# A change to a kernel

A Trainium2 kernel in Tile. Each change is traced through the code before it is run; then its result is given, and at the end why.

## The inputs

From the reference program:

~~~python
D_MODEL = 1024
BATCH = 1
SEQ = 512
DEPTH = 1
D_MIX = D_MODEL
ATTN_WIDTH = D_MIX // 2
N_DIFF_HEADS = 4
DIFF_HEAD_DIM = ATTN_WIDTH // (2 * N_DIFF_HEADS)
DIFF_V_DIM = 2 * DIFF_HEAD_DIM
ATTN_QK = N_DIFF_HEADS * 2 * DIFF_HEAD_DIM
POOL_WIDTH = D_MIX - ATTN_WIDTH
POOL_WINDOWS = (2, 4, 8, 16)
N_POOL_GROUPS = len(POOL_WINDOWS)
POOL_GROUP_DIM = POOL_WIDTH // N_POOL_GROUPS
D_IN_PROJ = 2 * ATTN_QK + ATTN_WIDTH + POOL_WIDTH
ROPE_THETA = 500000.0
ROPE_DIM = DIFF_HEAD_DIM // 4
Q_BLOCK = 128
N_EXPERTS = 32
TOP_K = 4
D_EXPERT = D_MODEL
SWIGLU_LIMIT = 7.0
SWIGLU_ALPHA = 1.702
MOE_BLOCK = 128
PLE_DIM = 256
EPS = 1e-6
kernel_name = "hybrid_diffattn_pool_moe_ple"
~~~

The reference program's inputs, by name, type and shape:

~~~text
x: float32 [1, 512, 1024]
p: float32 [1, 1, 512, 256]
positions: int32 [1, 512]
attn_norm: float32 [1, 1024]
w_in: float32 [1, 1024, 2048]
q_norm: float32 [1, 64]
k_norm: float32 [1, 64]
lam_q1: float32 [1, 64]
lam_k1: float32 [1, 64]
lam_q2: float32 [1, 64]
lam_k2: float32 [1, 64]
subln: float32 [1, 128]
w_pool: float32 [1, 4, 128, 128]
pool_scale: float32 [1, 512]
w_out: float32 [1, 1024, 1024]
ffn_norm: float32 [1, 1024]
w_router: float32 [1, 1024, 32]
b_router: float32 [1, 32]
w_gate: float32 [1, 32, 1024, 1024]
b_gate: float32 [1, 32, 1024]
w_up: float32 [1, 32, 1024, 1024]
b_up: float32 [1, 32, 1024]
w_down: float32 [1, 32, 1024, 1024]
b_down: float32 [1, 32, 1024]
ple_gate_norm: float32 [1, 1024]
w_ple_gate: float32 [1, 1024, 1024]
w_ple_proj: float32 [1, 256, 1024]
ple_post_norm: float32 [1, 1024]
~~~

## The kernel

This version passes the check below. Parts that the changes do not touch are left out, as marked.

~~~python
import math
from collections import deque
from contextlib import ExitStack
import numpy as np
import concourse.bass as bass
import concourse.tile as tile
from concourse import mybir
from concourse._compat import with_exitstack
F32 = mybir.dt.float32
F32R = mybir.dt.float32r
BF = mybir.dt.bfloat16
I32 = mybir.dt.int32
U32 = mybir.dt.uint32
AF = mybir.ActivationFunctionType
ALU = mybir.AluOpType
AX = mybir.AxisListType
P = 128
T = 512
# ... lines 19 to 25 stand in the diff
EPS = 1e-6
LAMBDA_INIT = 0.2
# ... lines 28 to 34 stand in the diff
NEG = -1.0e30
DUMMY = T
PRM = {}
CST = {}
def _fields(table, sizes):
    at = 0
    for name, n in sizes:
        table[name] = (at, n)
        at += n
    return at
NPRM = _fields(PRM, [("attn_norm", 8), ("qcol", 1), ("kcol", 1), ("q16", 16), ("k16", 16), ("lam", 256),
                     ("subln", 1), ("pscale", 4), ("ffn", 8), ("ple_gate", 8), ("b_router", NE),
                     ("w_router", 8 * NE)])
NCST = _fields(CST, [("ident", P), ("mask", P), ("before", P), ("slot1", C), ("iota", NE), ("freq", 8),
                     ("tok", 1), ("dummy", 1), ("pick", NE)])
@with_exitstack
def hybrid_layer(ctx: ExitStack, tc: tile.TileContext, x, xT, pT, pos, prm, cst, band, w_in, w_pool, w_out,
                 ffn_norm, ple_post_norm, w_gate, b_gate, w_up, b_up, w_down, b_down, w_ple_gate, w_ple_proj,
                 out):
    nc = tc.nc
    V, S, G, PE = nc.vector, nc.scalar, nc.gpsimd, nc.tensor
    keep = ctx.enter_context(tc.tile_pool(name="keep", bufs=1))
    dram = ctx.enter_context(tc.tile_pool(name="dram", bufs=1, space=bass.MemoryType.DRAM))
    psum = ctx.enter_context(tc.tile_pool(name="psum", bufs=1, space=bass.MemoryType.PSUM))
    ctx.enter_context(tc.manual_schedule())
    acc = dram.tile([T + C, D], F32, name="acc")
    table = dram.tile([T, D], F32, name="table")
    ring = keep.tile([P, NS, 2048], F32, name="ring")
    hi = keep.tile([P, NHL, D], F32R, name="hi")
    lo = keep.tile([P, NHL, D], F32R, name="lo")
    psA, psB, psC, psD = (psum.tile([P, 2, 512], F32, name=f"ps{n}") for n in "ABCD")
    prm_t = keep.tile([P, NPRM], F32, name="prm_t")
    cst_t = keep.tile([P, NCST], F32, name="cst_t")
    def par(name):
        at, n = PRM[name]
        return prm_t[:, at:at + n]
    def con(name):
        at, n = CST[name]
        return cst_t[:, at:at + n]
    free = deque(range(NS))
    def take():
        return free.popleft()
    def f32(ap):
        return ap.bitcast(F32)
# ... lines 79 to 82 left out
    def pump():
        while free and pending:
            slot = take()
            src, cell = pending.popleft()
# ... lines 87 to 89 left out
    def give(*slots):
        free.extend(slots)
        pump()
    def stream(src):
        cell = []
        pending.append((src, cell))
        return cell
    hl_next = [0]
    def split(cell, m, gain=None, to=None):
        slot = cell[0]
        if to is None:
            n = hl_next[0] % NHL
            hl_next[0] += 1
            h, l = hi[:, n, :], lo[:, n, :]
        else:
            h, l = to
        w = ring[:, slot, m * D:(m + 1) * D]
        if gain is None:
            S.activation(h, w, AF.Copy)
            V.tensor_sub(l, w, f32(h))
        else:
            S.activation(h, w, AF.Copy, scale=gain)
            V.scalar_tensor_tensor(l, w, gain, f32(h), op0=ALU.mult, op1=ALU.subtract)
        if m == 1:
            give(slot)
        return h, l
    def three(out_ap, xh, xl, wh, wl, first, last):
        PE.matmul(out_ap, xh, wh, start=first, stop=False, skip_group_check=True)
        PE.matmul(out_ap, xh, wl, start=False, stop=False, skip_group_check=True)
# ... lines 119 to 133 stand in the diff
        G.tensor_tensor(out=dst, in0=dst, in1=half[:, :n], op=ALU.pow)
    w_in_v = w_in.rearrange("(kt p) c -> p kt c", p=P)
    w_out_v = w_out.rearrange("(kt p) c -> p kt c", p=P)
    x_v = x.rearrange("(tt p) c -> p tt c", p=P)
    pro = ExitStack()
    pp = pro.enter_context(tc.tile_pool(name="pro", bufs=1))
    bigh = pp.tile([P, 4096], F32R, name="bigh")
    bigl = pp.tile([P, 4096], F32R, name="bigl")
    pos_t = pp.tile([P, NT], I32, name="pos_t")
    ffn_b = pp.tile([P, D], F32, name="ffn_b")
    nc.scalar.dma_start(prm_t, prm)
    nc.scalar.dma_start(cst_t, cst)
    nc.scalar.dma_start(pos_t, pos)
    V.memset(half, -0.5)
    es, onrm = [], []
    e_slot = slot_tile(es)
    e_buf = e_slot.rearrange("p (n k) -> p n k", n=4)
# ... lines 151 to 158 stand in the diff
    before = pp.tile([P, P], BF, name="before")
    ones = pp.tile([P, P], BF, name="ones")
# ... lines 161 to 178 stand in the diff
    ang = pp.tile([P, 6, NT, 8], F32, name="ang")
    cosv, sinv = ang[:, 4], ang[:, 5]
    posf = pp.tile([P, NT], F32, name="posf")
    qcol = pp.tile([P, 2], F32, name="qcol")
    wr = pp.tile([P, 8, NE], F32, name="wr")
    def angles():
        V.tensor_copy(posf, pos_t)
        base, red, tmp, k = ang[:, 0], ang[:, 1], ang[:, 2], ang[:, 3]
        for tt in range(NT):
# ... lines 188 to 195 stand in the diff
            V.tensor_scalar(k, base, 1.0 / two_pi, shift, op0=ALU.mult, op1=ALU.add)
            V.tensor_scalar(k, k, magic, None, op0=ALU.add)
            V.tensor_scalar(k, k, magic, None, op0=ALU.subtract)
            kf, rf = k.rearrange("p a b -> p (a b)"), red.rearrange("p a b -> p (a b)")
            bf = base.rearrange("p a b -> p (a b)")
            V.scalar_tensor_tensor(rf, kf, -c1, bf, op0=ALU.mult, op1=ALU.add)
            V.scalar_tensor_tensor(rf, kf, -c2, rf, op0=ALU.mult, op1=ALU.add)
            V.scalar_tensor_tensor(rf, kf, -c3, rf, op0=ALU.mult, op1=ALU.add)
            if shift:
                V.tensor_scalar(red, red, math.pi / 2, None, op0=ALU.add)
            V.tensor_scalar(red, red, 3.1415925, -3.1415925, op0=ALU.min, op1=ALU.max)
            S.activation(dst, red, AF.Sin)
    def small_params():
        V.tensor_copy(qcol[:, 0:1], par("qcol"))
        V.tensor_copy(qcol[:, 1:2], par("kcol"))
        for s in (0, 64):
            V.memset(qcol[s:s + 16, :], 1.0)
        V.tensor_mul(wr, par("w_router").rearrange("p (a b) -> p a b", a=8),
# ... lines 214 to 221 left out
    neg_lam = lam[:, 5:6]
# ... lines 223 to 225 left out
    def x_rms():
        for tt in range(NT):
            for hf in range(2):
                S.activation(sq, xrow(tt)[:, hf * 512:(hf + 1) * 512], AF.Square,
                             accum_out=rr[:, hf, tt:tt + 1])
        V.tensor_add(ssx, rr[:, 0, :], rr[:, 1, :])
        rsqrt(rr[:, 0, :], ssx, 1.0 / D)
        V.tensor_mul(rr[:, 1, :], rr[:, 0, :], rr[:, 0, :])
    banks = {0: (psA, psB), 1: (psC, psD), 2: (psA, psB), 3: (psC, psD)}
    def block(b):
        ps = banks[b]
        for c in range(4):
            i = 4 * b + c
            while len(ready) < min(16, i + NHL):
                n = len(ready)
                ready.append(split(wc[n // 2], n % 2))
            h, l = (t.rearrange("p (kt n) -> p kt n", kt=2) for t in ready[i])
            for k2 in range(2):
                kt = 2 * c + k2
                for tt in range(NT):
                    s = slice(tt * P, (tt + 1) * P)
                    three(ps[tt // 2][:, tt % 2, :], xh[:, kt, s], xl[:, kt, s], h[:, k2, :], l[:, k2, :],
# ... lines 248 to 254 stand in the diff
        for tt in range(NT):
            S.activation(sq, ps[tt // 2][:, tt % 2, :], AF.Square)
            V.tensor_reduce(f4[:, tt, :], sq.rearrange("p (a b) -> p a b", b=HD), axis=AX.X, op=ALU.add)
        V.tensor_mul(f4, f4, rr[:, 1, :, None].to_broadcast([P, NT, 8]))
        rsqrt(f, f, 1.0 / HD)
        V.tensor_mul(f4, f4, rr[:, 0, :, None].to_broadcast([P, NT, 8]))
        d = dst.rearrange("p (t a b) -> p t a b", t=NT, b=HD)
        for tt in range(NT):
# ... lines 263 to 288 stand in the diff
    nc.gpsimd.dma_start(acc[T:T + C, :], zero[:C, :D])
    give(zero_s[0])
# ... lines 291 to 301 stand in the diff
    for tt in range(NT):
        S.activation(v_t[:, tt, :], banks[2][tt // 2][:, tt % 2, :], AF.Copy, scale=rr[:, 0, tt:tt + 1])
    block(3)
    nc.gpsimd.dma_start(ffn_b, ffn_norm.partition_broadcast(P))
    u_t = slot_tile(us).rearrange("p (t c) -> p t c", t=NT)
    for tt in range(NT):
        V.tensor_scalar(u_t[:, tt, :], banks[3][tt // 2][:, tt % 2, :], rr[:, 0, tt:tt + 1], None, op0=ALU.mult)
    bps, pooled_s, ws = [], [], []
    bp = slot_tile(bps)
# ... lines 311 to 313 left out
    wp_t = bp[:, 1536:].rearrange("p (g d) -> p g d", g=4)
    qTs, kTs = [], []
    qT = slot_tile(qTs).rearrange("p (h t) -> p h t", h=NH)
    kT = slot_tile(kTs).rearrange("p (h t) -> p h t", h=NH)
    def rows(w, j):
        return w[256 * j:256 * (j + 1), :].rearrange("(q m) c -> q (m c)", m=2)
# ... lines 320 to 345 stand in the diff
    pump()
    cs = []
    for _ in range(2):
        n = hl_next[0] % NHL
        hl_next[0] += 1
        cs.append([t[:, n, :].rearrange("p (g t) -> p g t", g=2) for t in (hi, lo)])
    def pool_a(g):
        bank = psD[:, g % 2, :]
        for tt in range(NT):
            o = bank[:, tt * P:(tt + 1) * P]
            c = slice(g * P, (g + 1) * P)
            PE.matmul(o, u_t[:, tt, c], band_t[:, (4 + g) if tt else g, :], start=True, stop=tt == 0,
                      skip_group_check=True)
            if tt:
                PE.matmul(o, u_t[:, tt - 1, c], band_t[:, 8 + g, :], start=False, stop=True, skip_group_check=True)
        S.activation(pooled[:, g, :], bank, AF.Copy)
    def pool_b(g):
        bank = psD[:, g % 2, :]
        PE.matmul(bank, wp_t[:, g, :], pooled[:, g, :], start=True, stop=True)
        sc = par("pscale")[:, g:g + 1]
        h, l = (t[:, g % 2, :] for t in cs[g // 2])
# ... lines 367 to 429 stand in the diff
    mask = pp.tile([P, NE], F32, name="mask")
    maskb = pp.tile([P, NE], BF, name="maskb")
    macc = pp.tile([P, NE], BF, name="macc")
    v8 = pp.tile([P, 8], F32, name="v8")
    i8 = pp.tile([P, 8], U32, name="i8")
    i8f = pp.tile([P, 8], F32, name="i8f")
    parts = pp.tile([P, NE, 6], BF, name="parts")
    rest = pp.tile([P, NE], F32, name="rest")
    onehot = ring[:, pooled_s[0], :NE * C // 2].bitcast(BF).rearrange("p (a b) -> p a b", a=NE)
    lists = pp.tile([C, NE, 6], F32, name="lists")
    hts = []
    V.memset(macc, 0.0)
# ... lines 442 to 453 stand in the diff
            PE.transpose(bank[:, h * P:(h + 1) * P], on_t[:, h * P:(h + 1) * P], ident)
        th, tl = oth.rearrange("p a b -> p (a b)"), otl.rearrange("p a b -> p (a b)")
# ... lines 456 to 462 stand in the diff
        for hf in range(2):
# ... lines 464 to 480 stand in the diff
        for kt in range(8):
            PE.matmul(lp, hT[:, kt * P:(kt + 1) * P], wr[:, kt, :], start=kt == 0, stop=kt == 7)
        V.scalar_tensor_tensor(lg, lp, h2[:, 3:4], par("b_router"), op0=ALU.mult, op1=ALU.add)
        V.max(out=v8, in_=lg)
        V.max_index(out=i8, in_max=v8, in_values=lg)
        V.tensor_copy(i8f, i8)
        V.tensor_scalar(h2[:, 4:5], v8[:, 0:1], -1.0, None, op0=ALU.mult)
        S.activation(ex, lg, AF.Exp, bias=h2[:, 4:5], scale=1.0)
        V.tensor_scalar(mask, con("iota"), i8f[:, 0:1], None, op0=ALU.is_equal)
        for k in range(1, 4):
            V.scalar_tensor_tensor(mask, con("iota"), i8f[:, k:k + 1], mask, op0=ALU.is_equal, op1=ALU.add)
        V.tensor_copy(maskb, mask)
        V.tensor_mul(ex, ex, mask)
        V.tensor_reduce(h2[:, 5:6], ex, axis=AX.X, op=ALU.add)
        V.reciprocal(h2[:, 6:7], h2[:, 5:6])
        V.tensor_scalar(gate_tok[:, qt, :], ex, h2[:, 6:7], None, op0=ALU.mult)
        gt = gate_tok[:, qt, :]
        V.memset(parts[:, :, 1], float(qt * P))
        V.tensor_copy(parts[:, :, 3], gt)
        V.tensor_sub(rest, gt, parts[:, :, 3])
        V.tensor_copy(parts[:, :, 4], rest)
        V.tensor_sub(rest, rest, parts[:, :, 4])
        V.tensor_copy(parts[:, :, 5], rest)
    def f6(qt):
        pr = psC[:, 0, 64:64 + NE]
        PE.matmul(pr, before, maskb, start=True, stop=False)
# ... lines 507 to 592 stand in the diff
            PE.transpose(psD[:, kt // 4, (kt % 4) * C:(kt % 4 + 1) * C], src[:, 256 * j + m:256 * (j + 1):2],
                         ident[:C, :C])
        v = psD[:, :, :4 * C]
        h2d = dh.rearrange("p (a b) c -> p a (b c)", a=2)
        l2d = dl.rearrange("p (a b) c -> p a (b c)", a=2)
# ... lines 598 to 605 stand in the diff
        for lhs, w, last in ((th, h, False), (th, l, False), (tl, h, kt == 7)):
            for nn in range(2):
                s = slice(nn * 512, (nn + 1) * 512)
                PE.matmul(ps[:C, nn, :], lhs[:, kt, :], w[:, s], start=False, stop=last, skip_group_check=True)
    def flat(ps):
        return ps[:C].rearrange("p a b -> p (a b)")
    def clip_gate():
        V.tensor_scalar(gc, flat(psA), LIMIT, None, op0=ALU.min)
    def sig_gate():
        S.activation(sg, gc, AF.Sigmoid, scale=ALPHA)
# ... lines 616 to 631 stand in the diff
    for i in range(len(steps) + 4):
        while i < len(steps) and len(ready) < NHL and i + len(ready) < len(steps):
            _, _, kt, cell = steps[i + len(ready)]
            ready.append(split(cell, kt % 2))
        for fn in later.pop(i, ()):
            fn()
        if i >= len(steps):
            continue
        k, e, kt, _ = steps[i]
        hl = ready.popleft()
        def then(n, fn, i=i):
# ... lines 643 to 650 stand in the diff
                then(1, clip_gate)
# ... lines 652 to 673 stand in the diff
    ovi = sp.tile([P, 8], U32, name="ovi")
    ovf = sp.tile([P, 8], F32, name="ovf")
    one = sp.tile([P, NE], F32, name="one")
    tmp = sp.tile([P, NT, NE], F32, name="tmp")
    col = sp.tile([P, 4, NT], F32, name="col")
    oh = sp.tile([P, NT, C], F32, name="oh")
# ... lines 680 to 687 stand in the diff
    V.memset(val[:, :, 1], 1.0)
    count = nc.values_load(extra[0:1, 0:1], min_val=0, max_val=T * 4 // C)
    with tc.For_i(0, count):
        V.max(out=ov8, in_=left)
        V.max_index(out=ovi, in_max=ov8, in_values=left)
# ... lines 693 to 698 stand in the diff
        V.tensor_reduce(col[:, 0, :], tmp, axis=AX.X, op=ALU.add)
        V.tensor_mul(tmp, gate_tok, ob)
        V.tensor_reduce(val[:, :, 2], tmp, axis=AX.X, op=ALU.add)
        V.tensor_mul(tmp[:, 0, :], done, one)
        V.tensor_reduce(col[:, 1, 0:1], tmp[:, 0, :], axis=AX.X, op=ALU.add)
        V.tensor_scalar(col[:, 2, :], col[:, 0, :], col[:, 1, 0:1], None, op0=ALU.subtract)
        V.scalar_tensor_tensor(done, one, float(C), done, op0=ALU.mult, op1=ALU.add)
        V.scalar_tensor_tensor(left, one, -float(C), left, op0=ALU.mult, op1=ALU.add)
        for tt in range(NT):
            V.tensor_scalar(oh[:, tt, :], con("slot1"), col[:, 2, tt:tt + 1], None, op0=ALU.is_equal)
        for tt in range(NT):
            PE.matmul(psD[:C, 0, 0:3], oh[:, tt, :], val[:, tt, :], start=tt == 0, stop=tt == NT - 1)
        V.tensor_copy(ol[:, 0:3], psD[:C, 0, 0:3])
# ... lines 712 to 732 stand in the diff
                V.tensor_sub(lo[:, n, :], raw, f32(hi[:, n, :]))
                chunk_mm(ps, th, tl, (hi[:, n, :], lo[:, n, :]), kt)
            if m == 0:
                clip_gate()
                sig_gate()
            if m == 1:
                after_up()
                turn(uc, hth, htl)
        after_down(ol[:, 2:3], oi[:, 0:1])
# ... lines 742 to 744 left out
    pc = stream(w_ple_proj.rearrange("(q m) c -> q (m c)", m=2))
    gcell = [stream(rows(w_ple_gate, j)) for j in range(4)]
    post = take()
    ptc = stream(pT)
    pump()
    nc.scalar.dma_start(ring[:, post, :D], ple_post_norm.partition_broadcast(P))
# ... lines 751 to 768 left out
    for tt in range(NT):
        ps = (psA, psB, psC, psD)[tt]
        for nn in range(2):
# ... lines 772 to 775 left out
        S.activation(tsq, whole(ps), AF.Square, accum_out=es2[:, tt:tt + 1])
        V.tensor_scalar(es2[:, 4 + tt:5 + tt], es2[:, tt:tt + 1], 1.0 / D, EPS, op0=ALU.mult, op1=ALU.add)
        G.tensor_tensor(out=es2[:, 4 + tt:5 + tt], in0=es2[:, 4 + tt:5 + tt], in1=half[:, 0:1], op=ALU.pow)
# ... lines 779 to 782 left out
    for kt in range(8):
        g1 = par("ple_gate")[:, kt:kt + 1]
        to = None if kt < NHL else (w3h[:, kt - NHL, :], w3l[:, kt - NHL, :])
# ... lines 786 to 789 left out
    for tt in range(NT):
        nc.sync.dma_start(h_row(tt), acc[tt * P:(tt + 1) * P, :])
    for tt in range(NT):
        h = h_row(tt)
        S.activation(tsq, h, AF.Square, accum_out=es2[:, 8 + tt:9 + tt])
        V.tensor_scalar(es2[:, 12 + tt:13 + tt], es2[:, 8 + tt:9 + tt], 1.0 / D, EPS, op0=ALU.mult, op1=ALU.add)
        G.tensor_tensor(out=es2[:, 12 + tt:13 + tt], in0=es2[:, 12 + tt:13 + tt], in1=half[:, 0:1], op=ALU.pow)
        tp = (psC, psD)[tt % 2]
        for kt in range(8):
# ... lines 799 to 803 left out
        ps = (psA, psB)[tt % 2]
        for kt in range(8):
# ... lines 806 to 809 left out
        S.activation(tsq, whole(ps), AF.Sigmoid, scale=es2[:, 12 + tt:13 + tt])
# ... lines 811 to 814 left out
def _constants():
    f = np.float32
    c = np.zeros((P, NCST), f)
    def put(name, a):
        at, n = CST[name]
# ... lines 820 to 839 left out
def kernel(**inputs):
# ... lines 841 to 843 left out
    L = {k: (v if k == "x" else v[0]) for k, v in a.items() if k not in ("x", "positions", "p")}
    x = a["x"][0]
    prm = np.zeros((P, NPRM), np.float32)
    def put(name, v):
        at, n = PRM[name]
# ... lines 849 to 887 left out
~~~

## The check

Each version is built for the chip and then run in the instruction-level simulator with its race detector on. The run must end, and the outputs must be finite and agree with the reference within bounds. A version can fail by a data race, a semaphore race, a deadlock, NaN or inf, wrong values, a read of memory that it has not written, or a refusal by the build. The simulator fills memory that was never written with NaN and refuses most reads of bytes that still belong to an earlier tile. Tile gives a tile its slot at its first write; tiles of one tag take their slots in the order in which the code first writes them, while other ready work may be reordered; a deadlock over slots is found when the kernel is built.

## Change 1, to the kernel above

~~~diff
--- before.py
+++ after.py
@@ -19,7 +19,7 @@
 D = 1024
 NT = T // P
 NE = 32
-C = 96
+C = 128
 NH = 4
 HD = 64
 PLE = 256
@@ -28,7 +28,7 @@
 SCALE = 1.0 / 8.0
 NS = 12
 TURN_H = 4
-TURN_X = 3
+TURN_X = 2
 NHL = 6
 LIMIT = 7.0
 ALPHA = 1.702
@@ -119,15 +119,20 @@
         PE.matmul(out_ap, xl, wh, start=False, stop=last, skip_group_check=True)
     gates = keep.tile([C, NE], F32, name="gates")
     put = keep.tile([C, NE], I32, name="put")
-    get = keep.tile([C, NE], I32, name="get")
     rank = keep.tile([P, NT, NE], F32, name="rank")
     gate_tok = keep.tile([P, NT, NE], F32, name="gate_tok")
     left = keep.tile([P, NE], F32, name="left")
     done = keep.tile([P, NE], F32, name="done")
     extra = keep.tile([P, 1], I32, name="extra")
     half = keep.tile([P, 64], F32, name="half")
-    picks = keep.tile([64, NE], F32R, name="picks")
-    bias = keep.tile([64, 3, D], F32R, name="bias")
+    picks = keep.tile([P, NE], F32R, name="picks")
+    bias = keep.tile([P, 2, D], F32R, name="bias")
+    xg = keep.tile([C, D], F32, name="xg")
+    G.memset(xg, 0.0)
+    def gather(idx):
+        G.indirect_dma_start(out=xg, out_offset=None, in_=table,
+                             in_offset=bass.IndirectOffsetOnAxis(ap=idx, axis=0),
+                             bounds_check=T - 1, oob_is_err=False)
     def rsqrt(dst, src, scale):
         V.tensor_scalar(dst, src, scale, EPS, op0=ALU.mult, op1=ALU.add)
         n = dst.shape[-1]
@@ -151,8 +156,15 @@
     rope_t = e_slot[:, :1024].rearrange("p (c k) -> p c k", c=4)
     on_t = slot_tile(onrm)
     sq = on_t[:, 1536:2048]
-    xc = [stream(xT[:, c, :]) for c in range(2)]
-    wc = [stream(w_in_v[:, 4 * c:4 * c + 4, 0:512]) for c in range(2)]
+    xc, wc = [], []
+    for c in range(2):
+        xc.append([take()])
+        wc.append([take()])
+        for hf in range(2):
+            f = slice(hf * 1024, (hf + 1) * 1024)
+            nc.sync.dma_start(ring[:, xc[c][0], f], xT[:, c, f])
+            nc.sync.dma_start(ring[:, wc[c][0], f].rearrange("p (a b) -> p a b", a=2),
+                              w_in_v[:, 4 * c + 2 * hf:4 * c + 2 * hf + 2, 0:512])
     xs = [stream(x_v[:, 2 * c:2 * c + 2, :]) for c in range(2)]
     wc += [stream(w_in_v[:, 4 * c:4 * c + 4, b * 512:(b + 1) * 512]) for b in range(1, 4) for c in range(2)]
     pump()
@@ -161,18 +173,19 @@
     V.memset(ones, 1.0)
     xh = bigh.rearrange("p (kt t) -> p kt t", kt=8)
     xl = bigl.rearrange("p (kt t) -> p kt t", kt=8)
+    ready = []
     for kt in range(8):
         src = ring[:, xc[kt // 4][0], (kt % 4) * 512:(kt % 4 + 1) * 512]
         g = par("attn_norm")[:, kt:kt + 1]
         S.activation(xh[:, kt, :], src, AF.Copy, scale=g)
         V.scalar_tensor_tensor(xl[:, kt, :], src, g, f32(xh[:, kt, :]), op0=ALU.mult, op1=ALU.subtract)
-        if kt == 3:
-            ready = [split(wc[0], 0), split(wc[0], 1)]
-            give(xc[0][0])
-    give(xc[1][0])
+        if kt % 2 == 1:
+            ready.append(split(wc[kt // 4], (kt // 2) % 2))
+            if kt % 4 == 3:
+                give(xc[kt // 4][0])
     ident = con("ident")
     V.tensor_copy(before, con("before"))
-    V.tensor_copy(picks, con("pick")[:64, :])
+    V.tensor_copy(picks, con("pick"))
     rr = pp.tile([P, 3, NT], F32, name="rr")
     ssx = pp.tile([P, NT], F32, name="ssx")
     lam = pp.tile([P, 8], F32, name="lam")
@@ -188,8 +201,7 @@
             V.tensor_scalar(base[:, tt, :], con("freq"), posf[:, tt:tt + 1], None, op0=ALU.mult)
         two_pi = 2.0 * math.pi
         c1 = 6.28125
-        c2 = float(np.float32(np.float32(two_pi - c1).view(np.uint32) & np.uint32(0xFFFFF000)).astype(np.uint32).view(np.float32)) \
-            if False else 0.0019350051879882812
+        c2 = 0.0019350051879882812
         c3 = two_pi - c1 - c2
         magic = 12582912.0
         for dst, shift in ((sinv, 0.0), (cosv, 0.25)):
@@ -248,7 +260,7 @@
                           kt == 0, kt == 7)
     qs, ks, vs, us = [], [], [], []
     fac = pp.tile([P, 2, NT * 8], F32, name="fac")
-    def norm_heads(b, dst, g16):
+    def norm_heads(b, dst, g16, R):
         ps = banks[b]
         f = fac[:, b, :]
         f4 = f.rearrange("p (a b) -> p a b", a=NT)
@@ -263,26 +275,26 @@
             V.tensor_mul(d[:, tt], ps[tt // 2][:, tt % 2, :].rearrange("p (a b) -> p a b", b=HD),
                          f4[:, tt, :, None].to_broadcast([P, 8, HD]))
         d32 = dst.rearrange("p (a b) -> p a b", b=HD)
-        G.tensor_mul(d32[:, :, 0:16], d32[:, :, 0:16], g16[:, None, :].to_broadcast([P, 32, 16]))
+        R.tensor_mul(d32[:, :, 0:16], d32[:, :, 0:16], g16[:, None, :].to_broadcast([P, 32, 16]))
         tmp = rope_t.rearrange("p c (t a b) -> p c t a b", t=NT, a=8)
         cb = cosv[:, :, None, :].to_broadcast([P, NT, 8, 8])
         sb = sinv[:, :, None, :].to_broadcast([P, NT, 8, 8])
         t1, t2 = d[:, :, :, 0:8], d[:, :, :, 8:16]
-        G.tensor_mul(tmp[:, 0], t1, cb)
-        G.tensor_mul(tmp[:, 1], t2, sb)
-        G.tensor_mul(tmp[:, 2], t2, cb)
-        G.tensor_mul(tmp[:, 3], t1, sb)
-        G.tensor_sub(t1, tmp[:, 0], tmp[:, 1])
-        G.tensor_add(t2, tmp[:, 2], tmp[:, 3])
+        R.tensor_mul(tmp[:, 0], t1, cb)
+        R.tensor_mul(tmp[:, 1], t2, sb)
+        R.tensor_mul(tmp[:, 2], t2, cb)
+        R.tensor_mul(tmp[:, 3], t1, sb)
+        R.tensor_sub(t1, tmp[:, 0], tmp[:, 1])
+        R.tensor_add(t2, tmp[:, 2], tmp[:, 3])
     angles()
     small_params()
     block(0)
     x_rms()
     q_t = slot_tile(qs)
-    norm_heads(0, q_t, par("q16"))
+    norm_heads(0, q_t, par("q16"), G)
     block(1)
     k_t = slot_tile(ks)
-    norm_heads(1, k_t, par("k16"))
+    norm_heads(1, k_t, par("k16"), V)
     zero_s = []
     zero = slot_tile(zero_s)
     G.memset(zero[:C, :D], 0.0)
@@ -291,11 +303,13 @@
     bs = []
     b_raw = slot_tile(bs)
     for m, b in enumerate((b_gate, b_up, b_down)):
-        raw = b_raw[:64, (m % 2) * D:(m % 2 + 1) * D]
+        r0, n = (m % 2) * 64, m // 2
+        raw = b_raw[r0:r0 + 64, n * D:(n + 1) * D]
         for hf in range(2):
-            nc.gpsimd.dma_start(b_raw[32 * hf:32 * hf + 32, (m % 2) * D:(m % 2 + 1) * D], b)
-        S.activation(bias[:, m, :], raw, AF.Copy)
-        V.tensor_sub(bias[32:64, m, :], raw[32:64], f32(bias[32:64, m, :]))
+            nc.gpsimd.dma_start(raw[32 * hf:32 * hf + 32], b)
+        S.activation(bias[r0:r0 + 64, n, :], raw, AF.Copy)
+        low = bias[r0 + 32:r0 + 64, n, :]
+        V.tensor_sub(low, raw[32:64], f32(low))
     give(bs[0])
     block(2)
     v_t = slot_tile(vs).rearrange("p (t c) -> p t c", t=NT)
@@ -320,26 +334,24 @@
     order = []
     for e in range(NE + 1):
         if e < NE:
-            order += [("g", e, j) for j in range(4)]
-        if e > 0:
+            order += [(k, e, j) for k in "gu" for j in range(4)]
+        if 1 <= e <= NE:
             order += [("d", e - 1, j) for j in range(4)]
-        if e < NE:
-            order += [("u", e, j) for j in range(4)]
     mats = {"g": w_gate, "u": w_up, "d": w_down}
     outc = [stream(w_out_v[:, 2 * c:2 * c + 2, :]) for c in (2, 3, 0, 1)]
     cells = [stream(rows(mats[k][e], j)) for k, e, j in order]
-    n = 0
-    for src, dst, col in ((q_t, qT, 0), (k_t, kT, 1)):
+    def turn_qk(src, dst, col, h, n):
+        bank = (psA, psB)[(n // 2) % 2][:, n % 2, :]
         s3 = src.rearrange("p (t c) -> p t c", t=NT)
-        for h in range(NH):
-            bank = (psA, psB)[(n // 2) % 2][:, n % 2, :]
-            for tt in range(NT):
-                PE.transpose(bank[:, tt * P:(tt + 1) * P], s3[:, tt, h * P:(h + 1) * P], ident)
-            if n % 2 == 0:
-                S.activation(dst[:, h, :], bank, AF.Copy, scale=qcol[:, col:col + 1])
-            else:
-                V.tensor_scalar(dst[:, h, :], bank, qcol[:, col:col + 1], None, op0=ALU.mult)
-            n += 1
+        for tt in range(NT):
+            PE.transpose(bank[:, tt * P:(tt + 1) * P], s3[:, tt, h * P:(h + 1) * P], ident)
+        if n % 2 == 0:
+            S.activation(dst[:, h, :], bank, AF.Copy, scale=qcol[:, col:col + 1])
+        else:
+            V.tensor_scalar(dst[:, h, :], bank, qcol[:, col:col + 1], None, op0=ALU.mult)
+    for h in range(NH):
+        turn_qk(q_t, qT, 0, h, 2 * h)
+        turn_qk(k_t, kT, 1, h, 2 * h + 1)
     free.extend((qs[0], ks[0]))
     pooled = slot_tile(pooled_s).rearrange("p (g t) -> p g t", g=4)
     w_buf = slot_tile(ws).rearrange("p (n k) -> p n k", n=4)
@@ -367,63 +379,77 @@
         S.activation(h, bank, AF.Copy, scale=sc)
         V.scalar_tensor_tensor(l, bank, sc, f32(h), op0=ALU.mult, op1=ALU.subtract)
     wo = {}
-    def pool_done():
-        give(us[0], bps[0])
-        for kt in range(4):
-            wo[4 + kt] = split(outc[kt // 2], kt % 2)
-    def attn_w():
-        for kt in range(4):
-            s = slice(kt * D, (kt + 1) * D)
-            wo[kt] = split(outc[2 + kt // 2], kt % 2, to=(bigh[:, s], bigl[:, s]))
-    def out_part(tt, kts, xh_of, xl_of, first, last):
+    def pool_w(kt):
+        wo[4 + kt] = split(outc[kt // 2], kt % 2)
+    def attn_w(kt):
+        s = slice(kt * D, (kt + 1) * D)
+        wo[kt] = split(outc[2 + kt // 2], kt % 2, to=(bigh[:, s], bigl[:, s]))
+    def out_part(kts, xh_of, xl_of, first, last):
         for kt in kts:
             wh, wl = wo[kt]
             for nn in range(2):
                 s = slice(nn * 512, (nn + 1) * 512)
                 three(psD[:, nn, :], xh_of(kt), xl_of(kt), wh[:, s], wl[:, s], first and kt == kts[0],
                       last and kt == kts[-1])
-    def pool_out(tt):
+    def pool_out(tt, kts):
         s = slice(tt * P, (tt + 1) * P)
-        out_part(tt, (4, 5, 6, 7), lambda kt: cs[(kt - 4) // 2][0][:, kt % 2, s],
-                 lambda kt: cs[(kt - 4) // 2][1][:, kt % 2, s], True, False)
+        out_part(kts, lambda kt: cs[(kt - 4) // 2][0][:, kt % 2, s], lambda kt: cs[(kt - 4) // 2][1][:, kt % 2, s],
+                 4 in kts, False)
     units = [(qt, h) for qt in (3, 2, 1, 0) for h in range(NH)]
     st = pp.tile([P, 2, 8], F32, name="st")
     oth = pp.tile([P, NH, P], F32R, name="oth")
     otl = pp.tile([P, NH, P], F32R, name="otl")
-    ofac = pp.tile([P, 8], F32, name="ofac")
+    ofac = pp.tile([P, 12], F32, name="ofac")
     def score(i):
         qt, h = units[i]
         n = (qt + 1) * P
         ps = (psA, psB)[i % 2]
         q = slice(qt * P, n)
-        for c in range(2):
-            r = slice(c * HD, (c + 1) * HD)
-            PE.matmul(ps[:, c, :n], qT[r, h, q], kT[r, h, :n], start=True, stop=True)
+        for hf in range(2):
+            k = slice(hf * n // 2, (hf + 1) * n // 2)
+            for c in range(2):
+                r = slice(c * HD, (c + 1) * HD)
+                PE.matmul(ps[:, c, k], qT[r, h, q], kT[r, h, k], start=True, stop=True, skip_group_check=True)
+    def score_max(i):
+        qt, h = units[i]
+        n = (qt + 1) * P
+        ps = (psA, psB)[i % 2]
+        q = slice(qt * P, n)
         s = st[:, i % 2, :]
         V.tensor_add(ps[:, :, q], ps[:, :, q], con("mask")[:, None, :].to_broadcast([P, 2, P]))
         V.tensor_reduce(s[:, 0:2], ps[:, :, :n], axis=AX.X, op=ALU.max)
         V.tensor_scalar(s[:, 2:4], s[:, 0:2], -SCALE, None, op0=ALU.mult)
-        e = e_buf
-        for c in range(2):
-            S.activation(e[:, 2 * (i % 2) + c, :n], ps[:, c, :n], AF.Exp, bias=s[:, 2 + c:3 + c], scale=SCALE,
-                         accum_out=s[:, 4 + c:5 + c])
-        V.reciprocal(s[:, 6:8], s[:, 4:6])
-        V.tensor_mul(s[:, 7:8], s[:, 7:8], neg_lam)
-        e0, e1 = e[:, 2 * (i % 2), :n], e[:, 2 * (i % 2) + 1, :n]
-        G.tensor_scalar(e1, e1, s[:, 7:8], None, op0=ALU.mult)
-        V.scalar_tensor_tensor(w_buf[:, i % 2, :n], e0, s[:, 6:7], e1, op0=ALU.mult, op1=ALU.add)
-    def finish(i):
+    def score_exp(i):
+        qt, h = units[i]
+        n = (qt + 1) * P
+        ps = (psA, psB)[i % 2]
+        s = st[:, i % 2, :]
+        for c, to in ((1, s[:, 4:5]), (0, osum[:, qt % 2, h:h + 1])):
+            S.activation(e_buf[:, 2 * (i % 2) + c, :n], ps[:, c, :n], AF.Exp, bias=s[:, 2 + c:3 + c], scale=SCALE,
+                         accum_out=to)
+    def weigh(i):
+        qt, h = units[i]
+        n = (qt + 1) * P
+        s = st[:, i % 2, :]
+        V.reciprocal(s[:, 5:6], s[:, 4:5])
+        V.tensor_scalar(s[:, 6:7], s[:, 5:6], osum[:, qt % 2, h:h + 1], neg_lam, op0=ALU.mult, op1=ALU.mult)
+        e0, e1 = e_buf[:, 2 * (i % 2), :n], e_buf[:, 2 * (i % 2) + 1, :n]
+        V.scalar_tensor_tensor(w_buf[:, i % 2, :n], e1, s[:, 6:7], e0, op0=ALU.mult, op1=ALU.add)
+    def turn_w(i):
         qt, h = units[i]
         n = (qt + 1) * P
         bank = psC[:, 0, :]
         for kb in range(qt + 1):
             PE.transpose(bank[:, kb * P:(kb + 1) * P], w_buf[:, i % 2, kb * P:(kb + 1) * P], ident)
+        S.activation(w_buf[:, 2 + i % 2, :n], bank[:, :n], AF.Copy)
+    def mix(i):
+        qt, h = units[i]
         wT = w_buf[:, 2 + i % 2, :]
-        S.activation(wT[:, :n], bank[:, :n], AF.Copy)
         o = psC[:, 1, h * P:(h + 1) * P]
         for kb in range(qt + 1):
             PE.matmul(o, wT[:, kb * P:(kb + 1) * P], v_t[:, kb, h * P:(h + 1) * P], start=kb == 0, stop=kb == qt,
                       skip_group_check=True)
+    osum = pp.tile([P, 2, NH], F32, name="osum")
     h2 = pp.tile([P, 8], F32, name="h2")
     lg = pp.tile([P, NE], F32, name="lg")
     ex = pp.tile([P, NE], F32, name="ex")
@@ -442,12 +468,17 @@
     V.memset(parts[:, :, 2], 1.0)
     V.tensor_copy(parts[:, :, 0], con("tok").to_broadcast([P, NE]))
     def f1(qt):
-        o = psC[:, 1, :]
+        o = on_t[:, :512]
+        o3 = o.rearrange("p (a b) -> p a b", a=NH)
+        V.tensor_copy(o, psC[:, 1, :])
         S.activation(sq, o, AF.Square)
+        V.reciprocal(ofac[:, 8:12], osum[:, qt % 2, :])
         V.tensor_reduce(ofac[:, 0:4], sq.rearrange("p (a b) -> p a b", a=NH), axis=AX.X, op=ALU.add)
+        V.tensor_mul(ofac[:, 0:4], ofac[:, 0:4], ofac[:, 8:12])
+        V.tensor_mul(ofac[:, 0:4], ofac[:, 0:4], ofac[:, 8:12])
         rsqrt(ofac[:, 4:8], ofac[:, 0:4], 1.0 / P)
-        V.tensor_mul(on_t[:, :512].rearrange("p (a b) -> p a b", a=NH), o.rearrange("p (a b) -> p a b", a=NH),
-                     ofac[:, 4:8, None].to_broadcast([P, NH, P]))
+        V.tensor_mul(ofac[:, 4:8], ofac[:, 4:8], ofac[:, 8:12])
+        V.tensor_mul(o3, o3, ofac[:, 4:8, None].to_broadcast([P, NH, P]))
     def f2(qt):
         bank = psC[:, 0, :]
         for h in range(NH):
@@ -456,7 +487,7 @@
         S.activation(th, bank, AF.Copy, scale=sub8)
         V.scalar_tensor_tensor(tl, bank, sub8, f32(th), op0=ALU.mult, op1=ALU.subtract)
     def f3(qt):
-        out_part(qt, (0, 1, 2, 3), lambda kt: oth[:, kt, :], lambda kt: otl[:, kt, :], False, True)
+        out_part((0, 1, 2, 3), lambda kt: oth[:, kt, :], lambda kt: otl[:, kt, :], False, True)
         h = xrow(qt)
         V.tensor_add(h, h, psD.rearrange("p a b -> p (a b)"))
         nc.gpsimd.dma_start(acc[qt * P:(qt + 1) * P, :], h)
@@ -464,17 +495,16 @@
             S.activation(sq, h[:, hf * 512:(hf + 1) * 512], AF.Square, accum_out=h2[:, hf:hf + 1])
         V.tensor_add(h2[:, 2:3], h2[:, 0:1], h2[:, 1:2])
         rsqrt(h2[:, 3:4], h2[:, 2:3], 1.0 / D)
-    def f4(qt):
+    def f4(qt, hf):
         h = xrow(qt)
-        hT = on_t[:, 512:1536]
-        for hf in range(2):
-            for k in range(4):
-                kt = 4 * hf + k
-                PE.transpose(psD[:, hf, k * P:(k + 1) * P], h[:, kt * P:(kt + 1) * P], ident)
-        S.activation(hT[:, 0:512], psD[:, 0, :], AF.Copy)
-        V.tensor_copy(hT[:, 512:1024], psD[:, 1, :])
-        V.scalar_tensor_tensor(h, h, h2[:, 3:4], ffn_b, op0=ALU.mult, op1=ALU.mult)
-        nc.gpsimd.dma_start(table[qt * P:(qt + 1) * P, :], h)
+        for k in range(4):
+            kt = 4 * hf + k
+            PE.transpose(psC[:, 0, k * P:(k + 1) * P], h[:, kt * P:(kt + 1) * P], ident)
+        hT = on_t[:, 512 + 512 * hf:1024 + 512 * hf]
+        S.activation(hT, psC[:, 0, :], AF.Copy)
+        if hf == 1:
+            V.scalar_tensor_tensor(h, h, h2[:, 3:4], ffn_b, op0=ALU.mult, op1=ALU.mult)
+            nc.gpsimd.dma_start(table[qt * P:(qt + 1) * P, :], h)
     def f5(qt):
         hT = on_t[:, 512:1536]
         lp = psC[:, 0, :NE]
@@ -507,86 +537,109 @@
         PE.matmul(pr, ones, macc, start=False, stop=True)
         V.scalar_tensor_tensor(rank[:, qt, :], pr, 1.0, mask, op0=ALU.add, op1=ALU.mult)
         V.tensor_add(macc, macc, maskb)
-        rk = rank[:, qt, :]
-        sl = con("slot1")
-        for e0 in range(0, NE, 16):
-            V.tensor_tensor(onehot[:, e0:e0 + 16, :], rk[:, e0:e0 + 16, None].to_broadcast([P, 16, C]),
-                            sl[:, None, :].to_broadcast([P, 16, C]), op=ALU.is_equal)
-    def f7(qt):
+    def hot(qt, e0, e1):
+        rk = rank[:, qt, e0:e1]
+        V.tensor_tensor(onehot[:, e0:e1, :], rk[:, :, None].to_broadcast([P, e1 - e0, C]),
+                        con("slot1")[:, None, :].to_broadcast([P, e1 - e0, C]), op=ALU.is_equal)
+    def f7(qt, e0, e1):
         li = psC[:C, 0, 128:128 + NE * 6].rearrange("p (a b) -> p a b", b=6)
-        for e in range(NE):
+        for e in range(e0, e1):
             PE.matmul(li[:, e, :], onehot[:, e, :], parts[:, e, :], start=True, stop=True, skip_group_check=True)
         if qt == 3:
-            V.tensor_copy(lists, li)
+            V.tensor_copy(lists[:, e0:e1], li[:, e0:e1])
         else:
-            V.tensor_add(lists, lists, li)
-    stages = [f2, f3, f4, f5, f6, f7]
+            V.tensor_add(lists[:, e0:e1], lists[:, e0:e1], li[:, e0:e1])
+    dm = pp.tile([C, NE], F32, name="dm")
+    def indices(e0, e1):
+        d, L = dm[:, e0:e1], lists[:, e0:e1]
+        V.tensor_scalar(d, L[:, :, 2], -1.0, 1.0, op0=ALU.mult, op1=ALU.add)
+        V.scalar_tensor_tensor(d, d, con("dummy")[:C, :], L[:, :, 0], op0=ALU.mult, op1=ALU.add)
+        V.tensor_add(d, d, L[:, :, 1])
+        V.tensor_copy(put[:, e0:e1], d)
+        V.tensor_add(gates[:, e0:e1], L[:, :, 3], L[:, :, 4])
+        V.tensor_add(gates[:, e0:e1], gates[:, e0:e1], L[:, :, 5])
     score(0)
+    score_max(0)
+    score_exp(0)
+    pool_a(0)
+    pool_a(1)
     score(1)
-    for g in range(4):
-        pool_a(g)
+    score_max(1)
+    score_exp(1)
+    pool_w(0)
+    pool_w(1)
+    weigh(0)
+    pool_a(2)
+    pool_a(3)
+    pool_w(2)
+    pool_w(3)
     for g in range(4):
         pool_b(g)
-    pool_done()
-    attn_w()
-    todo = deque()
+    give(us[0], bps[0])
+    fill = {}
+    def at(i, fn):
+        fill.setdefault(i, []).append(fn)
+    for n, qt in enumerate((3, 2, 1, 0)):
+        i = 4 * n
+        if n == 0:
+            for kt in range(4):
+                at(i, lambda kt=kt: attn_w(kt))
+        at(i + 2, lambda qt=qt: pool_out(qt, (4, 5)))
+        at(i + 3, lambda qt=qt: pool_out(qt, (6, 7)))
+        at(i + 3, lambda qt=qt: f1(qt))
+        at(i + 4, lambda qt=qt: f2(qt))
+        at(i + 5, lambda qt=qt: f3(qt))
+        at(i + 6, lambda qt=qt: f4(qt, 0))
+        at(i + 7, lambda qt=qt: f4(qt, 1))
+        at(i + 8, lambda qt=qt: f5(qt))
+        at(i + 9, lambda qt=qt: f6(qt))
+        if n < 3:
+            at(i + 9, lambda qt=qt: hot(qt, 0, 16))
+            at(i + 10, lambda qt=qt: hot(qt, 16, 32))
+            at(i + 11, lambda qt=qt: f7(qt, 0, NE))
     for i in range(16):
-        qt, h = units[i]
-        if h == 0:
-            late = qt
-        finish(i)
+        turn_w(i)
+        if i + 1 < 16:
+            weigh(i + 1)
         if i + 2 < 16:
             score(i + 2)
-        if todo:
-            todo.popleft()()
-        if todo:
-            todo.popleft()()
-        if h == 3:
-            while todo:
-                todo.popleft()()
-            f1(qt)
-            pool_out(qt)
-            todo.extend([(lambda f=f, qt=qt: f(qt)) for f in stages])
+        mix(i)
+        if i + 2 < 16:
+            score_max(i + 2)
+            score_exp(i + 2)
+        for fn in fill.pop(i, ()):
+            fn()
     give(vs[0], qTs[0], kTs[0], es[0], ws[0])
-    while todo:
-        todo.popleft()()
+    for i in sorted(fill):
+        for fn in fill[i]:
+            fn()
+    FIRST = 4
+    for e0, e1 in ((0, FIRST), (FIRST, NE)):
+        hot(0, e0, e1)
+        f7(0, e0, e1)
+        indices(e0, e1)
+        if e0 == 0:
+            gather(put[:, 0:1])
     give(onrm[0], pooled_s[0], xs[0][0], xs[1][0])
     cnt = psC[:, 0, :NE]
     PE.matmul(cnt, ones, macc, start=True, stop=True)
-    sel = lists[:, :, 2]
-    dm = pp.tile([C, NE], F32, name="dm")
-    V.tensor_scalar(dm, sel, -1.0, 1.0, op0=ALU.mult, op1=ALU.add)
-    V.tensor_scalar(dm, dm, con("dummy")[:C, :], None, op0=ALU.mult)
-    V.tensor_add(dm, dm, lists[:, :, 0])
-    V.tensor_add(dm, dm, lists[:, :, 1])
-    V.tensor_copy(put, dm)
-    V.tensor_scalar(dm, dm, float(T - 1), None, op0=ALU.min)
-    V.tensor_copy(get, dm)
-    V.tensor_add(gates, lists[:, :, 3], lists[:, :, 4])
-    V.tensor_add(gates, gates, lists[:, :, 5])
     V.tensor_scalar(left, cnt, -float(C), None, op0=ALU.add)
     V.memset(done, float(C))
     V.tensor_scalar(ex, left, 0.0, None, op0=ALU.is_gt)
-    for k in range(1, 5):
+    for k in range(1, 4):
         V.scalar_tensor_tensor(ex, left, float(k * C), ex, op0=ALU.is_gt, op1=ALU.add)
     V.tensor_reduce(h2[:, 7:8], ex, axis=AX.X, op=ALU.add)
     V.tensor_copy(extra, h2[:, 7:8])
     pro.close()
     moe = ExitStack()
     mp = moe.enter_context(tc.tile_pool(name="moe", bufs=1))
-    xg = mp.tile([C, D], F32, name="xg")
-    xth = [mp.tile([P, 8, C], F32R, name=f"xth{n}") for n in range(2)]
-    xtl = [mp.tile([P, 8, C], F32R, name=f"xtl{n}") for n in range(2)]
+    xth = mp.tile([P, 8, C], F32R, name="xth")
+    xtl = mp.tile([P, 8, C], F32R, name="xtl")
     hth = mp.tile([P, 8, C], F32R, name="hth")
     htl = mp.tile([P, 8, C], F32R, name="htl")
     gc = mp.tile([C, D], F32, name="gc")
     sg = mp.tile([C, D], F32, name="sg")
     uc = mp.tile([C, D], F32, name="uc")
-    yt = mp.tile([C, D], F32, name="yt")
-    def gather(idx):
-        G.indirect_dma_start(out=xg, out_offset=None, in_=table,
-                             in_offset=bass.IndirectOffsetOnAxis(ap=idx, axis=0),
-                             bounds_check=T - 1, oob_is_err=False)
     def turn(src, dh, dl):
         for kt in range(8):
             j, m = divmod(kt, 2)
@@ -598,8 +651,9 @@
         S.activation(h2d, v, AF.Copy)
         V.tensor_sub(l2d, v, f32(h2d))
     def bias_mm(ps, m, lhs):
+        r0 = (m % 2) * 64
         for nn in range(2):
-            PE.matmul(ps[:C, nn, :], lhs, bias[:, m, nn * 512:(nn + 1) * 512], start=True, stop=False,
+            PE.matmul(ps[:C, nn, :], lhs, bias[r0:r0 + 64, m // 2, nn * 512:(nn + 1) * 512], start=True, stop=False,
                       skip_group_check=True)
     def chunk_mm(ps, th, tl, hl, kt):
         h, l = hl
@@ -616,16 +670,16 @@
         G.tensor_mul(gc, gc, sg)
     def after_up():
         V.tensor_scalar(uc, flat(psB), LIMIT, -LIMIT, op0=ALU.min, op1=ALU.max)
-        V.scalar_tensor_tensor(uc, uc, 1.0, gc, op0=ALU.add, op1=ALU.mult)
+        G.scalar_tensor_tensor(uc, uc, 1.0, gc, op0=ALU.add, op1=ALU.mult)
     def after_down(gate, idx):
-        S.activation(yt, flat(psC), AF.Copy, scale=gate)
-        G.indirect_dma_start(out=acc, out_offset=bass.IndirectOffsetOnAxis(ap=idx, axis=0), in_=yt, in_offset=None,
+        S.activation(sg, flat(psC), AF.Copy, scale=gate)
+        G.indirect_dma_start(out=acc, out_offset=bass.IndirectOffsetOnAxis(ap=idx, axis=0), in_=sg, in_offset=None,
                              bounds_check=T + C - 1, oob_is_err=True, compute_op=ALU.add)
-    def pick(e):
-        return picks[:, e:e + 1].to_broadcast([64, C])
-    gather(get[:, 0:1])
-    turn(xg, xth[0], xtl[0])
-    gather(get[:, 1:2])
+    def pick(e, m):
+        r0 = (m % 2) * 64
+        return picks[r0:r0 + 64, e:e + 1].to_broadcast([64, C])
+    turn(xg, xth, xtl)
+    gather(put[:, 1:2])
     steps = [(k, e, 2 * j + m, cells[i]) for i, (k, e, j) in enumerate(order) for m in range(2)]
     ready = deque()
     later = {}
@@ -643,8 +697,8 @@
             later.setdefault(i + n, []).append(fn)
         if k == "g":
             if kt == 0:
-                bias_mm(psA, 0, pick(e))
-            chunk_mm(psA, xth[e % 2], xtl[e % 2], hl, kt)
+                bias_mm(psA, 0, pick(e, 0))
+            chunk_mm(psA, xth, xtl, hl, kt)
             if e > 0 and kt == TURN_H:
                 turn(uc, hth, htl)
             if kt == 7:
@@ -652,22 +706,25 @@
                 then(2, sig_gate)
         elif k == "u":
             if kt == 0:
-                bias_mm(psB, 1, pick(e))
-            chunk_mm(psB, xth[e % 2], xtl[e % 2], hl, kt)
-            if kt == TURN_X and e + 1 < NE:
-                turn(xg, xth[(e + 1) % 2], xtl[(e + 1) % 2])
-                if e + 2 < NE:
-                    gather(get[:, e + 2:e + 3])
+                bias_mm(psB, 1, pick(e, 1))
+            chunk_mm(psB, xth, xtl, hl, kt)
             if kt == 7:
                 then(1, after_up)
-                if e == NE - 1:
-                    then(1, lambda: turn(uc, hth, htl))
+                if e == 0:
+                    turn(xg, xth, xtl)
+                    gather(put[:, 2:3])
         else:
             if kt == 0:
-                bias_mm(psC, 2, pick(e))
+                bias_mm(psC, 2, pick(e, 2))
             chunk_mm(psC, hth, htl, hl, kt)
+            if kt == TURN_X and e + 2 < NE:
+                turn(xg, xth, xtl)
+                if e + 3 < NE:
+                    gather(put[:, e + 3:e + 4])
+            if e == NE - 2 and kt == 7:
+                turn(uc, hth, htl)
             if kt == 7:
-                then(2, lambda e=e: after_down(gates[:, e:e + 1], put[:, e:e + 1]))
+                then(1, lambda e=e: after_down(gates[:, e:e + 1], put[:, e:e + 1]))
     ov = ExitStack()
     sp = ov.enter_context(tc.tile_pool(name="over", bufs=1))
     ov8 = sp.tile([P, 8], F32, name="ov8")
@@ -680,8 +737,8 @@
     val = sp.tile([P, NT, 3], F32, name="val")
     ol = sp.tile([C, 4], F32, name="ol")
     oi = sp.tile([C, 2], I32, name="oi")
-    epick = sp.tile([64, 2], F32, name="epick")
-    elhs = sp.tile([64, C], F32R, name="elhs")
+    epick = sp.tile([P, 2], F32, name="epick")
+    elhs = sp.tile([P, C], F32R, name="elhs")
     en = sp.tile([P, 1], I32, name="en")
     for tt in range(NT):
         V.tensor_scalar(val[:, tt, 0:1], con("tok"), float(tt * P), None, op0=ALU.add)
@@ -693,6 +750,10 @@
         V.tensor_copy(ovf, ovi)
         V.tensor_copy(en, ovi[:, 0:1])
         er = nc.sync.value_load(en[0:1, 0:1], min_val=0, max_val=NE - 1)
+        for m, w in enumerate((w_gate, w_up, w_down)):
+            we = w[bass.ds(er, 1)].rearrange("a k c -> (a k) c")
+            for j in range(4):
+                nc.sync.dma_start(ring[:, 4 * m + j, :], rows(we, j))
         V.tensor_scalar(one, con("iota"), ovf[:, 0:1], None, op0=ALU.is_equal)
         ob = one[:, None, :].to_broadcast([P, NT, NE])
         V.tensor_mul(tmp, rank, ob)
@@ -712,21 +773,16 @@
         V.tensor_scalar(ol[:, 3:4], ol[:, 1:2], -1.0, 1.0, op0=ALU.mult, op1=ALU.add)
         V.scalar_tensor_tensor(ol[:, 3:4], ol[:, 3:4], con("dummy")[:C, :], ol[:, 0:1], op0=ALU.mult, op1=ALU.add)
         V.tensor_copy(oi[:, 0:1], ol[:, 3:4])
-        V.tensor_scalar(ol[:, 3:4], ol[:, 3:4], float(T - 1), None, op0=ALU.min)
-        V.tensor_copy(oi[:, 1:2], ol[:, 3:4])
-        gather(oi[:, 1:2])
-        turn(xg, xth[0], xtl[0])
-        V.tensor_mul(tmp[:64, 0, :], f32(picks), one[:64, :])
-        V.tensor_reduce(epick[:, 0:1], tmp[:64, 0, :], axis=AX.X, op=ALU.add)
-        V.tensor_copy(elhs, epick[:, 0:1].to_broadcast([64, C]))
-        for ps, m, w, th, tl in ((psA, 0, w_gate, xth[0], xtl[0]), (psB, 1, w_up, xth[0], xtl[0]),
+        gather(oi[:, 0:1])
+        turn(xg, xth, xtl)
+        V.tensor_mul(tmp[:, 0, :], f32(picks), one)
+        V.tensor_reduce(epick[:, 0:1], tmp[:, 0, :], axis=AX.X, op=ALU.add)
+        V.tensor_copy(elhs, epick[:, 0:1].to_broadcast([P, C]))
+        for ps, m, w, th, tl in ((psA, 0, w_gate, xth, xtl), (psB, 1, w_up, xth, xtl),
                                  (psC, 2, w_down, hth, htl)):
-            we = w[bass.ds(er, 1)].rearrange("a k c -> (a k) c")
-            bias_mm(ps, m, elhs)
+            bias_mm(ps, m, elhs[(m % 2) * 64:(m % 2) * 64 + 64, :])
             for kt in range(8):
-                slot = (kt // 2) % 4
-                if kt % 2 == 0:
-                    nc.sync.dma_start(ring[:, slot, :], rows(we, kt // 2))
+                slot = 4 * m + kt // 2
                 n = kt % NHL
                 raw = ring[:, slot, (kt % 2) * D:(kt % 2 + 1) * D]
                 S.activation(hi[:, n, :], raw, AF.Copy)
~~~

### Trace

1. The diff in order.
 - `C` 96→128 and `TURN_X` 3→2.
 - keep pool: `get` removed, `picks` [P,NE], `bias` [P,2,D], `xg` moved in with a memset.
 - The first x and w_in loads are split into halves; early `split`s are interleaved.
 - `c2` becomes a literal. K's rope moves to Vector.
 - Bias rows are packed at partitions 0 and 64.
 - `order` becomes g, u, then d of e-1.
 - `turn_qk`, attention and the router stages are re-cut, and `f1` to `f6` are put in `fill`.
 - `indices` and the first `gather` come earlier.
 - A single `xth/xtl`; `sg` replaces `yt`; `after_up` ends on GpSimd.
 - The overflow loop loads twelve slots first.

2. SBUF space. keep: ring 98304, hi+lo 49152, prm 607·4=2428, cst 586·4=2344, bias 8192, xg 4096, and gates/put/rank/gate_tok/left/done/extra/half/picks about 1950. That is about 166470 B. pro: bigh+bigl 32768, ffn_b 4096, oth+otl 4096, wr 1024, ang 768, lists 768, before+ones 512, parts 384, fac 256, and small tiles about 1280. That is about 45950 B. The sum is near 212420 of about 212800. Against the passing kernel: slot1 +128, get −128, bias −4096, xg +4096, osum +32, ofac +16 (at most 32 padded); `dm` was already in this pool. Growth is at most 64 B, and the printed sum still has hundreds of bytes free. moe is 16384+12288, far smaller.

3. `C`=128 in shapes. `onehot` takes NE*C//2=2048 floats, exactly one slot. `turn` writes 4·128=512 columns per psD bank, exactly 2 KiB. `li` ends at column 320. acc has 640 rows and the zero DMA fills 512..639. Overflow thresholds are 0,128,256,384 on a `left` of at most 384, so no count is lost.

4. Slots: can `pool_w(0)` find `outc[0]` filled before `give(us[0], bps[0])`? es, onrm, xc×2, wc×2 and xs×2 leave 4, so wc2..5 fill. Splitting wc0 and giving xc0 admits wc6,7; wc1 and xc1 leave 2 free. Block 0 frees two (4), q_t 3, block 1 frees two (5), k_t 4; zero and b_raw are returned; block 2 frees two (6); v_t, u_t, bp, qT, kT leave 1. `free.extend((qs[0], ks[0]))` makes 3; pooled and w_buf leave 1. `pump()` fills outc[0]. `pool_w(1)` gives that slot and pump fills outc[1]; `pool_w(3)` gives it on to outc[2]; the later give fills outc[3]. It holds with exactly one slot.

5. hi/lo entries: two for `cs`, four for `pool_w`, six in all = NHL. `attn_w` goes to bigh/bigl, and MoE splits start after the fill. No live entry is recycled.

6. First loads: the wc half `4 * c + 2 * hf` of two 512-column rows lands at hf*1024, the old layout. kt=1,3,5,7 split wc0 m0, m1, wc1 m0, m1; `ready` has four entries in order, and block continues with n=4.

7. Scores: n=512, 384, 256, 128 are halved. The second half's start clears bits, not data, and nothing accumulates. Does row tile 64:128 share a bank with 0:64? c picks the bank, so each bank has one row tile.

8. Softmax algebra: s[6] = (1/sum1)·sum0·neg_lam, and w = e1·s6+e0 is sum0 times the old weight. f1 multiplies the squares by 1/sum0 twice and the final factor once, so the old result returns. osum parity: qt=3 uses 1, and units 4 and 5 (qt=2) use 0 at i=2,3 before f1(3); qt=1 first writes parity 1 at i=6, after it.

9. Buffers of unit i: i=0 does turn_w(0), weigh(1), score(2), mix(0), max/exp(2). exp(2) overwrites e_buf 0,1 after weigh(0). At i=15 only turn_w and mix remain.

10. Fill order. psD: pool_out(3) at 2 and 3, f3(3) at 5, pool_out(2) at 6; f4 now uses psC bank 0, so the open group survives. on_t: f4(2,0) at 10 follows f5(3) at 8. h2: f3(2) at 9 follows f5(3). parts: f7(3) at 11 precedes f5(2) at 12. qt=0: f3 at 17, f6 at 21, then hot/f7/indices for 0..4 and 4..32. The first gather follows the table write at 19.

11. Gather with `put`: inactive slots have indices from 512, above `T - 1`, and are skipped under `oob_is_err=False`. Would those rows be unwritten? `G.memset(xg, 0.0)` writes them all; later stale rows are finite, with gate 0, and add to dummy rows. The dummy constant's rows are in left-out lines; the bound is T+C-1=639.

12. MoE order g0 u0 g1 u1 d0 … g31 u31 d30 d31. xth: turned for 0 before, for 1 after u0 kt7, for 2 at d0 kt2 (g1, u1 done), for 31 at d29. hth: h0 turned at g1 kt4, h1 at g2 kt4 after d0, h31 after d30 kt7. uc(31) is made at d30 kt0, before that turn. psC: `then(1` runs after_down(30) before d31's bias matmul in the same trip. sg: after_down(0) falls at g2 kt0, its gating product long read, and sig_gate(2) follows as a tracked overwrite.

13. Bias: m=1 uses rows 64..127 for raw, bias and picks alike; m=2 uses rows 0..63, half 1. The subtract starts at 32 or 96 in all operands. `V.tensor_copy(picks, con("pick"))` now needs pick rows 64..127; the writer is in `_constants`, left out. cst is [P, NCST] throughout, so the rows are written; whether they repeat the one-hot pattern cannot be settled here.

14. `G.scalar_tensor_tensor(uc, uc, 1.0, gc...)`: all SBUF, no PSUM operand, so the GpSimd rule of the Trainium skill's PSUM page is met. Whether this opcode exists there the skill does not say.

15. Overflow loop: slots 0..11 are loaded after all steps; the PLE streams start after the loop. `elhs` halves match the bias rows, and epick covers all 128.

16. No printed line yields a fault. The riskiest new access is `split(outc[0])` before the give, closed by the one free slot; the open points are the pick rows and the GpSimd opcode. A pass is forecast.

Verdict before the run: it passes the check (chance of passing: 77 in 100).

### Result

The version was refused by the build.

~~~text
ValueError: I-1926: Engine Pool is invalid for TensorScalarPtr instruction. Must be DVE. A scalar_tensor_tensor runs only on the Vector engine (DVE), and the compiler refuses the program. Use nc.vector.scalar_tensor_tensor
  line 941, in kernel: hybrid_layer(tc, **args)
  line 691, in hybrid_layer: fn()
  line 673, in after_up: G.scalar_tensor_tensor(uc, uc, 1.0, gc, op0=ALU.add, op1=ALU.mult)
~~~

## Trying a fix

Step 14 of the trace left this opcode open. I-1926 refuses TensorScalarPtr on engine Pool and says it must be DVE, since scalar_tensor_tensor runs only on the Vector engine. Line 673 is `G.scalar_tensor_tensor(uc, uc, 1.0, gc, op0=ALU.add, op1=ALU.mult)` in `after_up`, reached through `fn()` at 691.

~~~diff
--- before.py
+++ after.py
@@ -671,5 +671,6 @@
     def after_up():
         V.tensor_scalar(uc, flat(psB), LIMIT, -LIMIT, op0=ALU.min, op1=ALU.max)
-        G.scalar_tensor_tensor(uc, uc, 1.0, gc, op0=ALU.add, op1=ALU.mult)
+        V.tensor_scalar(uc, uc, 1.0, None, op0=ALU.add)
+        G.tensor_mul(uc, uc, gc)
     def after_down(gate, idx):
         S.activation(sg, flat(psC), AF.Copy, scale=gate)
~~~

`V.tensor_scalar` with an immediate and `G.tensor_mul(gc, gc, sg)` both stand in the passing kernel, so the two forms build. Sum and product are unchanged, the final product stays on GpSimd, and the overflow loop takes the same function. No space is added, and Tile orders the two writes of `uc`. What remains is whether the left-out `_constants` repeats `pick` in rows 64..127, and any fault the refusal hid. A pass is likely. Chance of passing: 83 in 100.

The patched version passed the check.

The run confirms that the refusal is gone and the outputs agree, though the patched version was not run on a chip. The patch cures the fault for the check. It gives up part of the move: adding one returns to Vector as a separate instruction, and only the product stays on GpSimd. The overflow loop calls the same `after_up`, so no other place needs mending. The forecast's doubt about the left-out `_constants` was a guess; the pass shows no fault there.

## Why change 1 failed

The message gives the rule that decides the case: the opcode of `scalar_tensor_tensor` belongs to the Vector engine alone, so the build rejects it on GpSimd whatever its operands and shapes. In the passing kernel `V` issued that line of `after_up`, which protected it. The plain product is a different case: `sig_gate` already issues `G.tensor_mul(gc, gc, sg)`.

On a chip. The build refuses this version, so no program exists and nothing reaches a chip.

The trace in hindsight. Step 14 stopped short. It quoted the right line and its memory test holds, but it left open whether the opcode exists on GpSimd, which is the question that decides the case; step 16 still forecast a pass. Step 16's "No printed line yields a fault" is therefore false: the printed `G.scalar_tensor_tensor` line is the one refused.

The printed code gave a warning: every other printed `scalar_tensor_tensor` is on `V`, while `G` issues only plain tensor operations, a `tensor_scalar` that the change removes, memsets and DMAs. That is a hint; the rule itself comes from the message.

Step 2 holds: its pro items, with 1280 for small tiles, add to 45952, and its listed keep items add to about 166466, which agree with its rounded sums. Space does not bear on the refusal.

Step 13 called the rows of `con("pick")` unsettled. The patched version keeps `picks` over all partitions and passes, so that suspicion was no fault in the check.

To carry over. When a change moves an instruction to another engine, check that the engine accepts that opcode, separately from whether it can reach the operands' memory; a `scalar_tensor_tensor` is accepted only on Vector.
